# A change to a kernel

A Trainium2 kernel in Tile. Each change is traced through the code before it is run; then its result is given, and at the end why.

## The inputs

From the reference program:

~~~python
D_MODEL = 1024
BATCH = 1
SEQ = 256
DEPTH = 1
N_FOX_HEADS = 8
FOX_HEAD_DIM = 64
FOX_WIDTH = N_FOX_HEADS * FOX_HEAD_DIM
N_DIFF_HEADS = 4
DIFF_QK_DIM = 64
DIFF_V_DIM = 2 * DIFF_QK_DIM
DIFF_QK_WIDTH = N_DIFF_HEADS * 2 * DIFF_QK_DIM
DIFF_WIDTH = N_DIFF_HEADS * DIFF_V_DIM
MIX_WIDTH = FOX_WIDTH + DIFF_WIDTH
IN_SIZES = (FOX_WIDTH, FOX_WIDTH, FOX_WIDTH, N_FOX_HEADS,
            DIFF_QK_WIDTH, DIFF_QK_WIDTH, DIFF_WIDTH)
IN_WIDTH = sum(IN_SIZES)
IN_SPLITS = tuple(int(v) for v in np.cumsum(IN_SIZES)[:-1])
ROPE_THETA = 500000.0
ROPE_DIM = DIFF_QK_DIM // 4
D_FF = 2816
FFN_RESIDUAL_WEIGHT = 0.5
Q_BLOCK = 128
RMS_EPS = 1e-6
DEPTH_2 = 2
HEAD_DIM = 64
ROT_DIM = HEAD_DIM // 4
NORM_EPS = 1e-6
SB_HEADS = 4
NSA_HEADS = 8
NSA_GROUPS = 2
NSA_HPG = NSA_HEADS // NSA_GROUPS
NSA_CMP_LEN = 32
NSA_CMP_STRIDE = 16
NSA_CMP_HIDDEN = 2 * HEAD_DIM
NSA_SEL_LEN = 64
NSA_SEL_N = 16
NSA_WINDOW = 512
NSA_FORCED_SCORE = 1.0e4
DSA_HEADS = 4
DSA_IDX_HEADS = 8
def setup_inputs(seed=0):
    out = dict(first_inputs(seed))
    for name, value in second_inputs(seed + 1).items():
        if name != "x":
            out[name + "_2"] = value
    return out
def setup_inputs(seed=0):
    import zlib
    import numpy as np
    out = dict(_drawn_inputs(seed))
    spreads = {}
    factors = {'ffn1_post_g': 3.334,
     'mix_post_g': 3.116,
     'fox_forget_b': 8.0,
     'diff_lambda_q1': 8.0,
     'diff_subln_g': 3.782,
     'ffn2_pre_g': 4.312,
     'ffn2_post_g': 5.721,
     'ffn1_norm_2': 5.329,
     'mix_norm_2': 3.568,
     'nsa_q_norm_2': 8.0,
     'nsa_k_norm_2': 8.0,
     'nsa_cmp_pe_2': 3.966,
     'dsa_q_norm_2': 8.0,
     'dsa_k_norm_2': 8.0,
     'ffn2_norm_2': 6.838}
    for name, (base, spread) in spreads.items():
        noise = np.random.default_rng([zlib.crc32(name.encode()), seed]).standard_normal(out[name].shape)
        drawn = base * np.exp(spread * noise) if base else spread * noise
        out[name] = jnp.asarray(drawn.astype(out[name].dtype))
    for name, factor in factors.items():
        out[name] = (out[name] * factor).astype(out[name].dtype)
    return out
~~~

## The kernel

This version passes the check below. Parts that the changes do not touch are left out, as marked.

~~~python
from contextlib import ExitStack
import numpy as np
import concourse.bass as bass
import concourse.tile as tile
from concourse import mybir
F32 = mybir.dt.float32
F32R = mybir.dt.float32r
BF = mybir.dt.bfloat16
AF = mybir.ActivationFunctionType
OP = mybir.AluOpType
AX = mybir.AxisListType
PSUM = bass.MemoryType.PSUM
P = 128
S = 256
D = 1024
FF = 2816
EPS = 1e-6
NEG = -(2.0 ** 100)
INV = -(2.0 ** 120)
MARK = -(2.0 ** 126)
THETA = 500000.0
RAW = 5
HILO = 5
TAIL = 4
_F32_COLS = [("ident", 128), ("ntriu", 128), ("negl", 128), ("neg1", 128), ("strict", 128),
             ("vis", 256), ("invis", 256), ("cos16", 2 * 16), ("sin16", 2 * 16),
             ("cos8", 2 * 8), ("sin8", 2 * 8), ("cosc", 16), ("sinc", 16),
             ("bmv", 8), ("bmk", 32), ("cval", 2)]
_BF_COLS = [("identb", 128), ("mask0", 512), ("mask1", 512), ("smask0", 512), ("smask1", 512),
            ("cmask", 256)]
def _offsets(cols):
    out, o = {}, 0
    for n, w in cols:
        out[n] = (o, w)
        o += w
    return out, o
F32_OFF, F32_W = _offsets(_F32_COLS)
BF_OFF, BF_W = _offsets(_BF_COLS)
def _rope_np(pos, rot):
    inv = (np.float32(THETA) ** (-np.arange(0, rot, 2, dtype=np.float32) / np.float32(rot))).astype(np.float32)
    ang = pos.astype(np.float32)[:, None] * inv[None, :]
    c, s = np.cos(ang).astype(np.float32), np.sin(ang).astype(np.float32)
    return np.concatenate([c, c], 1), np.concatenate([-s, s], 1)
def make_consts():
    import ml_dtypes
# ... lines 46 to 48 left out
    def f(n, v):
        o, w = F32_OFF[n]
        a[:, o:o + w] = np.asarray(v, np.float32).reshape(P, w)
    def g(n, v):
        o, w = BF_OFF[n]
        b[:, o:o + w] = np.asarray(v, np.float32).reshape(P, w)
# ... lines 55 to 69 left out
    slot = i % 16
# ... lines 71 to 84 left out
    g("mask1", np.concatenate([z, m] * 2, 1))
    sm = np.where(lt, 0.0, NEG)
    g("smask0", np.concatenate([sm, z] * 2, 1))
    g("smask1", np.concatenate([sm] * 4, 1))
    ok = (np.arange(16)[None, None, :] * 16 + 31 <= t[:, :, None])
    ok[:, :, 15] = False
    cm = np.where(ok, 0.0, NEG)
    g("cmask", np.repeat(cm[:, :, None, :], 8, axis=2))
    sel = np.zeros((8, 8, P), np.float32)
    for q in range(8):
        sel[q, q] = 1.0
    return {"const_f": a, "const_b": b.astype(ml_dtypes.bfloat16), "const_sel": sel.reshape(8, 8 * P)}
class K:
    def __init__(self, ctx, tc, d):
        self.tc, self.nc, self.d = tc, tc.nc, d
        nc = self.nc
        pool = lambda n, b=1, **k: ctx.enter_context(tc.tile_pool(name=n, bufs=b, **k))
        self.cpool = pool("const")
        self.wpool = pool("w", 4)
        self.gpool = pool("gain", 2)
        self.spool = pool("scr", 2)
        self.xpool = pool("xT", 1)
        self.small = pool("small", 6)
        self.psum = pool("ps", 1, space=PSUM)
        self.n = 0
        self.x = []
        for t in range(2):
            xt = self.cpool.tile([P, D], F32, name=f"x{t}")
            nc.sync.dma_start(out=xt, in_=d["x"][0, t * P:(t + 1) * P, :])
            self.x.append(xt)
        cf = self.cpool.tile([P, F32_W], F32, name="cf")
        cb = self.cpool.tile([P, BF_W], BF, name="cb")
# ... lines 117 to 121 left out
        self.mhalf = self.cpool.tile([P, 8], F32, name="mhalf")
        nc.vector.memset(self.mhalf, -0.5)
    def nm(self, s):
        self.n += 1
        return f"{s}_{self.n}"
    def tile(self, pool, shape, tag, dt=F32, bufs=None):
        kw = {} if bufs is None else {"bufs": bufs}
        return pool.tile(shape, dt, tag=tag, name=self.nm(tag), **kw)
    def mm(self, shape=(P, 512)):
        return self.tile(self.psum, list(shape), "mm", bufs=4)
    def po(self, shape=(P, 512)):
        return self.tile(self.psum, list(shape), "po", bufs=2)
    def tp(self, shape=(P, 4, P)):
        return self.tile(self.psum, list(shape), "tp", bufs=2)
    def sm(self, w, tag="sm"):
        return self.tile(self.small, [P, w], f"{tag}{w}")
    def load(self, w, r0, nk, c0, n):
        nc = self.nc
        raw = self.tile(self.wpool, [P, nk, n], "raw", bufs=RAW)
        nc.sync.dma_start(out=raw, in_=w[r0:r0 + nk * P, c0:c0 + n].rearrange("(k p) n -> p k n", p=P))
        hi = self.tile(self.wpool, [P, nk, n], "hi", F32R, bufs=HILO)
        lo = self.tile(self.wpool, [P, nk, n], "lo", F32R, bufs=HILO)
        nc.scalar.copy(hi, raw)
        nc.vector.tensor_sub(lo, raw, hi.bitcast(F32))
        return hi, lo
    def wtiles(self, w, r0, nk, c0, n):
        step = max(1, 1024 // n)
        for k0 in range(0, nk, step):
            m = min(step, nk - k0)
            hi, lo = self.load(w, r0 + k0 * P, m, c0, n)
            yield k0, [(hi[:, k], lo[:, k]) for k in range(m)]
    def mm3(self, out, xh, xl, wh, wl, first, last):
        nc = self.nc
        nc.tensor.matmul(out, xh, wh, start=first, stop=False)
        nc.tensor.matmul(out, xh, wl, start=False, stop=False)
        nc.tensor.matmul(out, xl, wh, start=False, stop=last)
    def rsqrt(self, out, ss, scale, eps, w=1):
        nc = self.nc
        nc.vector.tensor_scalar(out=out, in0=ss, scalar1=scale, scalar2=eps, op0=OP.mult, op1=OP.add)
        nc.gpsimd.tensor_tensor(out=out, in0=out, in1=self.mhalf[:, :w], op=OP.pow)
    def gain(self, g, scale=None):
        t = self.tile(self.gpool, [P, D], "gain")
        self.nc.gpsimd.dma_start(out=t, in_=g.partition_broadcast(P))
        return t
    def split_T(self, src, hi, lo, k0=0):
        nc = self.nc
        n = src.shape[1] // P
        p = self.tp([P, n, P])
        for i in range(n):
            nc.tensor.transpose(p[:, i], src[:, i * P:(i + 1) * P], self.ident)
        nc.scalar.copy(hi[:, k0:k0 + n], p)
        nc.vector.tensor_sub(lo[:, k0:k0 + n], p, hi[:, k0:k0 + n].bitcast(F32))
    def prenorm(self, t, g):
        nc = self.nc
        xg = self.tile(self.spool, [P, D], "xg", bufs=1)
        hi = self.tile(self.xpool, [P, 8, P], f"xh{t}", F32R)
        lo = self.tile(self.xpool, [P, 8, P], f"xl{t}", F32R)
# ... lines 179 to 182 left out
        junk = self.tile(self.spool, [P, D], "junk", bufs=1)
        ss = self.sm(1, "ss")
        nc.scalar.activation(junk, self.x[t], AF.Square, accum_out=ss)
        rs = self.sm(1, "rs")
        self.rsqrt(rs, ss, 1.0 / D, EPS)
        return hi, lo, rs
    def prenorms(self, gd):
        g = self.gain(gd)
        return [self.prenorm(t, g) for t in range(2)]
    def finish(self, t, ps, weight, post):
        nc = self.nc
        if post is None:
            for h in range(2):
                c = slice(512 * h, 512 * h + 512)
                nc.vector.scalar_tensor_tensor(out=self.x[t][:, c], in0=ps[h], scalar=weight,
                                               in1=self.x[t][:, c], op0=OP.mult, op1=OP.add)
            return
        ss = self.sm(2, "ss")
        junk = self.tile(self.spool, [P, D], "junk", bufs=1)
        for h in range(2):
            nc.scalar.activation(junk[:, 512 * h:512 * h + 512], ps[h], AF.Square, accum_out=ss[:, h:h + 1])
        s1 = self.sm(1, "s1")
        nc.vector.tensor_add(s1, ss[:, 0:1], ss[:, 1:2])
        rs = self.sm(1, "rs")
        self.rsqrt(rs, s1, 1.0 / (D * weight * weight), EPS / (weight * weight))
        tmp = self.tile(self.spool, [P, D], "xg", bufs=1)
        for h in range(2):
            c = slice(512 * h, 512 * h + 512)
            nc.vector.scalar_tensor_tensor(out=tmp[:, c], in0=ps[h], scalar=rs, in1=post[:, c],
                                           op0=OP.mult, op1=OP.mult)
            nc.vector.tensor_add(self.x[t][:, c], self.x[t][:, c], tmp[:, c])
    def ffn(self, gd, wg, gc0, wu, uc0, wd, postd):
        nc, tc = self.nc, self.tc
        xs = self.prenorms(gd)
        post = self.gain(postd) if postd is not None else None
        with tc.tile_pool(name=self.nm("ffn"), bufs=1) as fp:
            aT = [[], []]
            pend = []
            def flush():
                for t, a, ahi, alo in pend:
                    self.split_T(a, ahi, alo)
                pend.clear()
            for c0 in range(0, FF, 512):
                n = min(512, FF - c0)
                ps = {}
                for name, w, base in (("g", wg, gc0), ("u", wu, uc0)):
                    for t in range(2):
                        ps[name, t] = self.mm((P, n)) if name == "g" else self.po((P, n))
                    for k0, ws in self.wtiles(w, 0, 8, base + c0, n):
                        for t in range(2):
                            for k, (wh, wl) in enumerate(ws):
                                self.mm3(ps[name, t], xs[t][0][:, k0 + k], xs[t][1][:, k0 + k],
                                         wh, wl, k0 + k == 0, k0 + k == 7)
                    if name == "g":
                        flush()
                for t in range(2):
                    sg = self.tile(fp, [P, n], "sg", bufs=2)
                    nc.scalar.activation(sg, ps["g", t], AF.Silu, scale=xs[t][2])
                    a = self.tile(fp, [P, n], "a", bufs=2)
                    nc.vector.scalar_tensor_tensor(out=a, in0=ps["u", t], scalar=xs[t][2], in1=sg,
                                                   op0=OP.mult, op1=OP.mult)
                    ahi = self.tile(fp, [P, n // P, P], f"ah{c0}_{t}", F32R)
                    alo = self.tile(fp, [P, n // P, P], f"al{c0}_{t}", F32R)
                    for k in range(n // P):
                        aT[t].append((ahi[:, k], alo[:, k]))
                    pend.append((t, a, ahi, alo))
            flush()
            self.out_proj(wd, range(FF // P), lambda t, k: aT[t][k], 0.5, post)
    def accs(self):
        return [[self.mm(), self.mm()], [self.po(), self.po()]]
    def small_gain(self, pool, g, reps, tag):
        n = g.shape[0]
        t = self.tile(pool, [P, reps, n], tag)
        self.nc.gpsimd.dma_start(out=t, in_=bass.AP(tensor=g.tensor, offset=g.offset,
                                                    ap=[[0, P], [0, reps], [1, n]]))
        return t
    def proj(self, xs, w, c0, n, evac, mk=None):
        mk = mk or self.mm
        ps = [mk((P, n)) for _ in range(2)]
        for k0, ws in self.wtiles(w, 0, 8, c0, n):
            for t in range(2):
                for k, (wh, wl) in enumerate(ws):
                    self.mm3(ps[t], xs[t][0][:, k0 + k], xs[t][1][:, k0 + k], wh, wl,
                             k0 + k == 0, k0 + k == 7)
        for t in range(2):
            evac(t, ps[t])
    def scaled(self, out, src, s):
        self.nc.scalar.activation(out, src, AF.Copy, scale=s)
    def rope(self, x, cos, sin, half):
        nc = self.nc
        g, nd = x.shape[1], 2 * half
        a = self.tile(self.small, [P, g, nd], "ropea", bufs=2)
        b = self.tile(self.small, [P, g, nd], "ropeb", bufs=2)
        bc = lambda v: v[:, None, :].to_broadcast([P, g, v.shape[1]])
        nc.vector.tensor_mul(b[:, :, :half], x[:, :, half:nd], bc(sin[:, :half]))
        nc.vector.tensor_mul(b[:, :, half:], x[:, :, :half], bc(sin[:, half:]))
        nc.vector.tensor_mul(a, x[:, :, :nd], bc(cos))
        nc.vector.tensor_add(x[:, :, :nd], a, b)
    def head_norm(self, x, g):
        nc = self.nc
        G, n = x.shape[1], x.shape[2]
        sq = self.tile(self.spool, [P, G, n], "junk", bufs=1)
        nc.scalar.activation(sq, x, AF.Square)
        ss = self.sm(G, "hs")
        nc.vector.tensor_reduce(out=ss, in_=sq, axis=AX.X, op=OP.add)
        rs = self.sm(G, "hr")
        self.rsqrt(rs, ss, 1.0 / n, EPS, G)
        nc.vector.tensor_mul(x, x, rs[:, :, None].to_broadcast([P, G, n]))
        nc.vector.tensor_mul(x, x, g)
    def transposes(self, srcs, dst):
        p = self.tp([P, len(srcs), P])
        for i, s in enumerate(srcs):
            self.nc.tensor.transpose(p[:, i], s, self.ident)
        self.evac(dst, p)
        return p
    def evac(self, dst, p):
        self.ev = getattr(self, "ev", 0) + 1
        if self.ev % 2:
            self.nc.scalar.copy(dst, p)
        else:
            self.nc.vector.tensor_copy(dst, p)
    def softmax_banks(self, pool, t, banks, qk, mask, scale, tag, extra=None, bufs=3):
# ... lines 305 to 307 left out
        for heads in banks:
            nh = len(heads)
            sc = self.mm((P, nh, nk))
            nc.tensor.matmul(sc.rearrange("p h k -> p (h k)"), self.cb["identb"], mask(nh * nk),
                             start=True, stop=False)
            if extra is not None:
                for i, h in enumerate(heads):
                    extra(h, sc[:, i], nk)
# ... lines 316 to 321 left out
        for heads, sc in zip(banks, scs):
            nh = len(heads)
            mx = self.sm(nh, "mx")
            nc.vector.tensor_reduce(out=mx, in_=sc, axis=AX.X, op=OP.max)
            nb = self.sm(nh, "nb")
            nc.vector.tensor_scalar(out=nb, in0=mx, scalar1=-scale, scalar2=None, op0=OP.mult)
            pt = self.tile(pool, [P, nh, nk], "P" + tag, bufs=bufs)
            den = self.sm(nh, "den")
            for i in range(nh):
                nc.scalar.activation(pt[:, i], sc[:, i], AF.Exp, bias=nb[:, i:i + 1], scale=scale,
                                     accum_out=den[:, i:i + 1])
            out.append((heads, pt, den))
        return out
    def mask_causal(self, t):
        return lambda w: self.cb["mask0" if t == 0 else "mask1"][:, :w]
    def prob_T(self, pool, t, pt, tag, bufs=3):
        nh = pt.shape[1]
        PT = self.tile(pool, [P, nh * (t + 1), P], "PT" + tag, bufs=bufs)
        self.transposes([pt[:, i, b * P:(b + 1) * P] for i in range(nh) for b in range(t + 1)], PT)
        return PT
    def pv(self, out, PT, i, t, v):
        for b in range(t + 1):
            self.nc.tensor.matmul(out, PT[:, i * (t + 1) + b], v(b), start=b == 0, stop=b == t)
    def recip(self, src, w, tag):
        r = self.sm(w, tag)
        self.nc.vector.reciprocal(r, src)
        return r
    def mixer1(self):
        nc, tc, d = self.nc, self.tc, self.d
        xs = self.prenorms(d["mix_pre_g"][0])
        post = self.gain(d["mix_post_g"][0])
        w = d["w_in"][0]
        with tc.tile_pool(name="mix1", bufs=1) as mp:
            T = lambda shape, tag, bufs=1, dt=F32: self.tile(mp, shape, tag, dt, bufs)
            sel = T([8, 8 * P], "sel")
            nc.gpsimd.dma_start(out=sel, in_=d["const_sel"])
            gsub = self.small_gain(mp, d["diff_subln_g"][0], 4, "gsub")
            fb = self.small_gain(mp, d["fox_forget_b"][0], 1, "fb")[:, 0]
            lv = T([P, 4, 64], "lv")
            for i, n in enumerate(("q1", "k1", "q2", "k2")):
                nc.gpsimd.dma_start(out=lv[:, i], in_=d["diff_lambda_" + n][0].partition_broadcast(P))
            lp = T([P, 2, 64], "lp")
            nc.vector.tensor_mul(lp, lv[:, 0::2], lv[:, 1::2])
            ls = self.sm(2, "ls")
            nc.vector.tensor_reduce(out=ls, in_=lp, axis=AX.X, op=OP.add)
            le = self.sm(2, "le")
            nc.scalar.activation(le, ls, AF.Exp)
            nlam = T([P, 1], "nlam")
            nc.vector.tensor_sub(nlam, le[:, 1:2], le[:, 0:1])
            nc.vector.tensor_scalar(out=nlam, in0=nlam, scalar1=-0.2, scalar2=None, op0=OP.add)
            def qk_evac(dst, roped):
                def f(t, ps):
                    tok = T([P, 512], "tok", 4)
                    self.scaled(tok, ps, xs[t][2])
                    if roped:
                        self.rope(tok.rearrange("p (g d) -> p g d", d=64), self.c["cos16"][:, 16 * t:16 * t + 16],
                                  self.c["sin16"][:, 16 * t:16 * t + 16], 8)
                    self.transposes([tok[:, i * P:(i + 1) * P] for i in range(4)], dst[:, :, t * P:(t + 1) * P])
                return f
            def v_evac(dst):
                return lambda t, ps: self.scaled(dst[t], ps, xs[t][2])
            dv = [T([P, 512], f"dv{t}") for t in range(2)]
            fv = [T([P, 512], f"fv{t}") for t in range(2)]
# ... lines 385 to 390 left out
            for t in range(2):
                nh = 4 if t == 0 else 2
                ps = self.po((P, 4, P))
                for h0 in range(0, 4, nh):
                    banks = [[(h, s) for h in range(h0, h0 + nh)] for s in range(2)]
                    qk = lambda hs, t=t: (dqT[64 * hs[1]:64 * hs[1] + 64, hs[0], t * P:(t + 1) * P],
                                          dkT[64 * hs[1]:64 * hs[1] + 64, hs[0]])
                    (_, p1, den1), (_, p2, den2) = self.softmax_banks(mp, t, banks, qk, self.mask_causal(t),
                                                                      0.125, "")
                    r1 = self.recip(den1, nh, "r1")
# ... lines 401 to 407 left out
                    PT = self.prob_T(mp, t, p1, "")
                    for i in range(nh):
                        h = h0 + i
                        self.pv(ps[:, h], PT, i, t, lambda b, h=h: dv[b][:, h * P:(h + 1) * P])
                sq = self.tile(self.spool, [P, 4, P], "junk", bufs=1)
                nc.scalar.activation(sq, ps, AF.Square)
                ss = self.sm(4, "hs")
                nc.vector.tensor_reduce(out=ss, in_=sq, axis=AX.X, op=OP.add)
                rs = self.sm(4, "hr")
                self.rsqrt(rs, ss, 1.0 / (P * 0.8 * 0.8), EPS / (0.8 * 0.8), 4)
                o = T([P, 4, P], "o", 2)
                nc.vector.tensor_mul(o, ps, rs[:, :, None].to_broadcast([P, 4, P]))
                nc.vector.tensor_mul(o, o, gsub)
                oT[t, 1] = (T([P, 4, P], f"oh{t}", 1, F32R), T([P, 4, P], f"ol{t}", 1, F32R))
# ... lines 422 to 425 left out
            def fg_evac(t, ps):
                g = self.sm(8, "fg")
                nc.vector.scalar_tensor_tensor(out=g, in0=ps, scalar=xs[t][2], in1=fb, op0=OP.mult, op1=OP.add)
                e = self.sm(8, "fe")
                nc.scalar.activation(e, g, AF.Abs)
                nc.scalar.activation(e, e, AF.Exp, scale=-1.0)
                nc.scalar.activation(e, e, AF.Ln, bias=1.0)
                l = T([P, 8], f"lf{t}")
                nc.vector.scalar_tensor_tensor(out=l, in0=g, scalar=0.0, in1=e, op0=OP.min, op1=OP.subtract)
                nc.vector.tensor_scalar(out=l, in0=l, scalar1=8.0, scalar2=None, op0=OP.mult)
                lf.append(l)
# ... lines 437 to 446 left out
            def decay(h, out, nk):
                nc.tensor.matmul(out, sel[:, h * P:(h + 1) * P], cT[:, :nk], start=False, stop=False)
            for t in range(2):
# ... lines 450 to 452 left out
                for h0 in range(0, 4, nh):
# ... lines 454 to 456 left out
                    for heads, pt, den in self.softmax_banks(mp, t, banks, qk, self.mask_causal(t), 0.125,
                                                             "", decay):
                        nc.vector.reciprocal(rd[:, heads[0]:heads[-1] + 1:2], den)
                        PT = self.prob_T(mp, t, pt, "")
                        for i, h in enumerate(heads):
                            self.pv(ps[:, h], PT, i, t, lambda b, h=h: fv[b][:, h * 64:(h + 1) * 64])
                o = T([P, 8, 64], "o", 2)
                nc.vector.tensor_mul(o, ps, rd[:, :, None].to_broadcast([P, 8, 64]))
                oT[t, 0] = (self.tile(self.xpool, [P, 4, P], f"xh{t}", F32R), self.tile(self.xpool, [P, 4, P], f"xl{t}", F32R))
                self.split_T(o.rearrange("p h d -> p (h d)"), *oT[t, 0])
            self.out_proj(d["w_out"][0], [4, 5, 6, 7, 0, 1, 2, 3],
                          lambda t, k: tuple(v[:, k % 4] for v in oT[t, k // 4]), 1.0, post)
    def out_proj(self, w, order, lhs, weight, post):
        acc = self.accs()
        tail = []
        order = list(order)
        for i, kt in enumerate(order):
            wh, wl = self.load(w, kt * P, 1, 0, D)
            for t in range(2):
                for h in range(2):
                    def f(t=t, h=h, kt=kt, i=i, wh=wh, wl=wl):
                        xh, xl = lhs(t, kt)
                        self.mm3(acc[t][h], xh, xl, wh[:, 0, 512 * h:512 * h + 512],
                                 wl[:, 0, 512 * h:512 * h + 512], i == 0, i == len(order) - 1)
                    if i >= len(order) - TAIL and t == 1:
                        tail.append(f)
                    else:
                        f()
        for f in tail:
            f()
        for t in range(2):
            self.finish(t, acc[t], weight, post)
    def mixer2(self, l):
        nc, tc, d = self.nc, self.tc, self.d
        G = lambda n: d[n + "_2"][l]
# ... lines 492 to 494 left out
        with ExitStack() as outer:
            mp = outer.enter_context(tc.tile_pool(name=f"mix2_{l}", bufs=1))
            T = lambda shape, tag, bufs=1, dt=F32: self.tile(mp, shape, tag, dt, bufs)
            toks = [slice(0, P), slice(P, S)]
            cs = lambda t, n: (c["cos%d" % n][:, n * t:n * t + n], c["sin%d" % n][:, n * t:n * t + n])
            gA = T([P, 5, 64], "gA")
            nc.gpsimd.dma_start(out=gA[:, 0:4], in_=self.rep(G("dsa_q_norm"), 4))
# ... lines 502 to 514 left out
            peT = T([P, 32], "peT")
            p = self.tp([P, 32])
            nc.tensor.transpose(p, pe, self.ident[:32, :32])
            nc.vector.tensor_copy(peT, p)
            rs8, rsh = [], []
            for t in range(2):
                a = T([P, 1], f"rs8_{t}")
                nc.vector.tensor_scalar(out=a, in0=xs[t][2], scalar1=0.125, scalar2=None, op0=OP.mult)
                b = T([P, 1], f"rsh_{t}")
                nc.vector.tensor_scalar(out=b, in0=xs[t][2], scalar1=0.5, scalar2=None, op0=OP.mult)
                rs8.append(a)
                rsh.append(b)
            inner = ExitStack()
            ip = inner.enter_context(tc.tile_pool(name=f"mix2i_{l}", bufs=1))
            I = lambda shape, tag, bufs=1, dt=F32: self.tile(ip, shape, tag, dt, bufs)
            iT = I([P, 3, S], "iT")
            wi = [I([P, 8], f"wi{t}") for t in range(2)]
            def idx_evac(t, ps):
                tok = T([P, 296], "tok", 3)
                self.scaled(tok, ps, xs[t][2])
                self.rope(tok[:, :288].rearrange("p (g d) -> p g d", d=32), *cs(t, 8), 4)
                nc.vector.tensor_scalar(out=wi[t], in0=tok[:, 288:296], scalar1=0.0625, scalar2=None, op0=OP.mult)
                kd = I([P, 4, 32], "ikd", 2)
                nc.vector.tensor_copy(kd, tok[:, 256:288][:, None, :].to_broadcast([P, 4, 32]))
                self.transposes([tok[:, 0:P], tok[:, P:2 * P], kd.rearrange("p r d -> p (r d)")], iT[:, :, toks[t]])
            self.proj(xs, w, 2456, 296, idx_evac)
            dT = T([P, 3, S], "dT")
            dv = [T([P, 64], f"dv{t}") for t in range(2)]
            gate = [T([P, 24], f"ngate{t}") for t in range(2)]
            def dsa_evac(t, ps):
                tok = T([P, 408], "tok", 3)
                self.scaled(tok, ps, xs[t][2])
                nc.vector.tensor_copy(dv[t], tok[:, 344:408])
                self.sigmoid(gate[t], tok[:, 0:24])
                qk = tok[:, 24:344].rearrange("p (g d) -> p g d", d=64)
                self.head_norm(qk, gA)
                self.rope(qk, *cs(t, 16), 8)
                kd = I([P, 2, 64], "dkd", 2)
                nc.vector.tensor_copy(kd, tok[:, 280:344][:, None, :].to_broadcast([P, 2, 64]))
                self.transposes([tok[:, 24:152], tok[:, 152:280], kd.rearrange("p r d -> p (r d)")], dT[:, :, toks[t]])
            self.proj(xs, w, 2048, 408, dsa_evac)
            M = []
            for t in range(2):
                nk = P * (t + 1)
                vis, invis = c["vis"][:, S - nk:], c["invis"][:, S - nk:]
                acc = I([P, nk], f"iacc{t}")
                lgs = [self.mm((P, 2, nk)) for _ in range(4)]
                first = True
                for r in range(2):
                    for b in range(4):
                        bs = slice(32 * b, 32 * b + 32)
                        nc.tensor.matmul(lgs[b][:, r], iT[bs, r, toks[t]], iT[bs, 2, :nk], start=True, stop=True)
                for b in range(4):
                    rl = I([P, 2, nk], "rl", 2)
                    nc.scalar.activation(rl, lgs[b], AF.Relu)
                    for r in range(2):
                        h = 4 * r + b
                        nc.vector.scalar_tensor_tensor(out=acc, in0=rl[:, r], scalar=wi[t][:, h:h + 1],
                                                       in1=invis if first else acc, op0=OP.mult, op1=OP.add)
                        first = False
                for r in range(8):
# ... lines 576 to 583 left out
            def sb_evac(t, ps):
                tok = T([P, 512], "tok", 3)
                self.scaled(tok[:, :256], ps[:, :256], rs8[t])
                self.scaled(tok[:, 256:], ps[:, 256:], xs[t][2])
                self.transposes([tok[:, i * P:(i + 1) * P] for i in range(4)], sT[:, :, toks[t]])
            self.proj(xs, w, 0, 512, sb_evac)
            sbv = [T([P, 256], f"sbv{t}") for t in range(2)]
            self.proj(xs, w, 512, 256, lambda t, ps: self.scaled(sbv[t], ps, xs[t][2]))
            oa = [T([P, 256], f"oa{t}") for t in range(2)]
            po = self.po((P, 2, 4, 64))
            for s in range(2):
                hs = slice(64 * s, 64 * s + 64)
                nsp, zs = [], []
                for b in range(2):
# ... lines 598 to 604 left out
                    nc.scalar.activation(e, z, AF.Abs)
                    nc.scalar.activation(e, e, AF.Exp, scale=-1.0)
                    nc.scalar.activation(e, e, AF.Ln, bias=1.0)
                    sp = T([P, 2, n], "sp", 2)
# ... lines 609 to 612 left out
                    zs.append(zt)
                flat = lambda v: v.rearrange("p h k -> p (h k)")
                R = [self.mm((P, 2, S)), self.mm((P, 2, P))]
                nc.tensor.matmul(flat(R[0]), cb["identb"], cb["smask0"], start=True, stop=False)
# ... lines 617 to 623 left out
                for t in range(2):
                    for r in range(2):
                        h = 2 * r + s
                        v = lambda b: sbv[b][:, 64 * h:64 * h + 64]
                        nc.tensor.matmul(po[:, t, h], zs[0][:, r, toks[t]], v(0), start=True, stop=t == 0)
                        if t == 1:
                            nc.tensor.matmul(po[:, t, h], zs[1][:, r], v(1), start=False, stop=True)
            for t in range(2):
                self.evac(oa[t].rearrange("p (h d) -> p h d", d=64), po[:, t])
            XS = I([P, 4, S], "XS")
            nc.gpsimd.memset(XS[64:, :, S - 1:], 0.0)
            sel = [T([P, 4, 64], f"selk{t}") for t in range(2)]
            vS = [T([P, 2, P], f"vS{t}") for t in range(2)]
            def c_evac(t, ps):
                dup = I([P, 4, 2, 64], "dup", 2)
                self.scaled(dup, ps[:, :256].rearrange("p (g d) -> p g d", d=64)[:, :, None, :]
                            .to_broadcast([P, 4, 2, 64]), xs[t][2])
                self.scaled(sel[t][:, 0:2], ps[:, 256:384].rearrange("p (g d) -> p g d", d=64), xs[t][2])
                self.scaled(vS[t][:, 0], ps[:, 384:512], xs[t][2])
                p = self.tp((P, 4, P))
                for i in range(4):
                    nc.tensor.transpose(p[:, i], dup[:, i].rearrange("p r d -> p (r d)"), self.ident)
                nc.vector.tensor_copy(XS[:64, :, toks[t]], p[:64])
                if t == 0:
                    nc.scalar.copy(XS[64:, :, 0:P - 1], p[64:, :, 1:])
                else:
                    nc.scalar.copy(XS[64:, :, P - 1:S - 1], p[64:])
            self.proj(xs, w, 1280, 512, c_evac)
            w1 = []
            for v in range(2):
                w1.append([])
                for a in range(2):
                    u = self.tile(self.wpool, [P, 8, P], "raw", bufs=RAW)
                    nc.sync.dma_start(out=u, in_=G("nsa_cmp_w1")[v, 1024 * a:1024 * a + 1024]
                                      .rearrange("(m p) h -> p m h", p=P))
                    w1[v] += [u[:, m] for m in range(8)]
            kT = T([P, 2, S], "kT")
            def s_evac(t, ps):
                self.scaled(sel[t][:, 2:4], ps[:, 0:128].rearrange("p (g d) -> p g d", d=64), xs[t][2])
                self.scaled(vS[t][:, 1], ps[:, 128:256], xs[t][2])
                self.head_norm(sel[t], gS)
                self.rope(sel[t], *cs(t, 16), 8)
                self.transposes([sel[t][:, 2 * i:2 * i + 2].rearrange("p g d -> p (g d)") for i in range(2)],
                                kT[:, :, toks[t]])
            self.proj(xs, w, 1792, 256, s_evac)
            kcT = T([P, 32], "kcT")
            vcW = T([P, 8, 64], "vcW")
            for v in range(2):
# ... lines 672 to 681 left out
                for m in range(16):
                    nc.tensor.matmul(hp, w1[v][m], op[:, m].rearrange("p g c -> p (g c)"),
                                     start=m == 0, stop=m == 15)
                sg = self.sm(32, "csg")
                self.sigmoid(sg, hp)
                hid = I([P, 4, 32], "hid", 2)
# ... lines 688 to 691 left out
                if v == 0:
# ... lines 693 to 695 left out
                    self.rope(kc, c["cosc"], c["sinc"], 8)
                    kd = I([32, 2, 64], "kcd")
                    nc.vector.tensor_copy(kd, kc[:32].to_broadcast([32, 2, 64]))
                    p = self.tp((P, 32))
                    nc.tensor.transpose(p, kd.rearrange("p r d -> p (r d)"), self.ident[:32, :32])
                    nc.vector.tensor_mul(kcT, p, c["bmk"])
                else:
                    nc.vector.tensor_mul(vcW, cp[:, None, :].to_broadcast([P, 8, 64]),
                                         c["bmv"][:, :, None].to_broadcast([P, 8, 64]))
            nqT = T([P, 4, S], "nqT")
            def nq_evac(t, ps):
                tok = T([P, 4, 2, 64], "tok", 3)
                self.scaled(tok, ps.rearrange("p (g j d) -> p j g d", g=2, j=4), xs[t][2])
                q = tok.rearrange("p j g d -> p (j g) d")
                self.head_norm(q, gQ[:, None, :].to_broadcast([P, 8, 64]))
                self.rope(q, *cs(t, 16), 8)
                self.transposes([tok[:, j].rearrange("p g d -> p (g d)") for j in range(4)], nqT[:, :, toks[t]])
            self.proj(xs, w, 768, 512, nq_evac)
            inner.close()
            lp = outer.enter_context(tc.tile_pool(name=f"mix2l_{l}", bufs=1))
            L = lambda shape, tag, bufs=1, dt=F32: self.tile(lp, shape, tag, dt, bufs)
            oc = [L([P, 256], f"oc{t}") for t in range(2)]
            for t in range(2):
                po = self.po((P, 4, 64))
                qk = lambda h, t=t: (dT[64 * (h % 2):64 * (h % 2) + 64, h // 2, toks[t]],
                                     dT[64 * (h % 2):64 * (h % 2) + 64, 2])
                mask = lambda n, t=t: M[t][:, None, :].to_broadcast([P, 2, P * (t + 1)])
                rd = T([P, 4], "rdc", 2)
                for heads, pt, den in self.softmax_banks(mp, t, [[0, 2], [1, 3]], qk, mask, 0.125, ""):
                    nc.vector.reciprocal(rd[:, heads[0]:heads[-1] + 1:2], den)
                    PT = self.prob_T(lp, t, pt, "c", 2)
                    for i, h in enumerate(heads):
                        self.pv(po[:, h], PT, i, t, lambda b: dv[b])
                nc.vector.tensor_mul(oc[t].rearrange("p (h d) -> p h d", d=64), po,
                                     rd[:, :, None].to_broadcast([P, 4, 64]))
            ob = []
            for t in range(2):
# ... lines 733 to 737 left out
                s3 = sc.rearrange("p (h k) -> p h k", k=16)
                mx = self.sm(8, "mx")
                nc.vector.tensor_reduce(out=mx, in_=s3, axis=AX.X, op=OP.max)
                pc = L([P, 8, 16], "pc", 2)
                nc.vector.tensor_sub(pc, s3, mx[:, :, None].to_broadcast([P, 8, 16]))
                nc.scalar.activation(pc, pc, AF.Exp, scale=0.125)
                den = self.sm(8, "den")
                nc.vector.tensor_reduce(out=den, in_=pc, axis=AX.X, op=OP.add)
                rd = T([P, 2, 4], "rdb", 2)
# ... lines 747 to 758 left out
            for t in range(2):
                gt = gate[t].rearrange("p (h b) -> p h b", b=3)
                nh = 4 if t == 0 else 2
                for br in range(2):
                    po = self.po((P, 8, 64))
                    rd = T([P, 8], "rdb2", 2)
                    for j0 in range(0, 4, nh):
                        banks = [[4 * g + j for j in range(j0, j0 + nh)] for g in range(2)]
                        qk = lambda h, t=t, br=br: (nqT[64 * (h // 4):64 * (h // 4) + 64, h % 4, toks[t]],
                                                    kT[64 * (h // 4):64 * (h // 4) + 64, br])
                        for heads, pt, den in self.softmax_banks(mp, t, banks, qk, self.mask_causal(t), 0.125, ""):
                            nc.vector.reciprocal(rd[:, heads[0]:heads[-1] + 1], den)
                            PT = self.prob_T(lp, t, pt, "")
                            for i, h in enumerate(heads):
                                self.pv(po[:, h], PT, i, t, lambda b, h=h: vS[b][:, br, 64 * (h // 4):64 * (h // 4) + 64])
                    nc.vector.tensor_mul(rd, rd, gt[:, :, 1 + br])
                    tmp = L([P, 8, 64], "obt", 1)
                    nc.vector.tensor_mul(tmp, po, rd[:, :, None].to_broadcast([P, 8, 64]))
                    nc.vector.tensor_add(ob[t], ob[t], tmp)
            mg = [self.tile(self.spool, [P, D], n, bufs=1) for n in ("xg", "junk")]
            order = [("c", 2, 2, oc), ("a", 0, 2, oa), ("b", 1, 4, ob)]
            for bi, (name, gi, nk, o) in enumerate(order):
                gl = [L([P, D], "gl", 3) for t in range(2)]
                for h in range(2):
                    self.proj(xs, G("w_gate"), gi * D + 512 * h, 512,
                              lambda t, ps, h=h: self.scaled(gl[t][:, 512 * h:512 * h + 512], ps, rsh[t]))
                oT = []
                for t in range(2):
                    src = o[t] if nk == 2 else o[t].rearrange("p h d -> p (h d)")
                    if nk == 2:
                        hi, lo = L([P, nk, P], "oTh", 2, F32R), L([P, nk, P], "oTl", 2, F32R)
                    else:
                        hi, lo = L([P, nk, P], "PT", 3, F32R), T([P, nk, P], "P", 3, F32R)
                    self.split_T(src, hi, lo)
# ... lines 793 to 800 left out
                for t in range(2):
                    for h in range(2):
                        cc = slice(512 * h, 512 * h + 512)
                        nc.scalar.activation(gl[t][:, cc], gl[t][:, cc], AF.Tanh)
                        dst = mg[t][:, cc] if bi == 0 else gl[t][:, cc]
                        nc.vector.scalar_tensor_tensor(out=dst, in0=gl[t][:, cc], scalar=1.0, in1=acc[t][h],
                                                       op0=OP.add, op1=OP.mult)
# ... lines 808 to 810 left out
            for t in range(2):
                hi = self.tile(self.xpool, [P, 8, P], f"xh{t}", F32R)
                lo = self.tile(self.xpool, [P, 8, P], f"xl{t}", F32R)
                for h in range(2):
                    self.split_T(mg[t][:, 512 * h:512 * h + 512], hi, lo, 4 * h)
                mT.append((hi, lo))
            self.out_proj(G("w_out"), range(8), lambda t, k: (mT[t][0][:, k], mT[t][1][:, k]), 0.5, None)
    def rep(self, g, reps):
        return bass.AP(tensor=g.tensor, offset=g.offset, ap=[[0, P], [0, reps], [1, g.shape[0]]])
    def sigmoid(self, out, x):
        nc = self.nc
        nc.vector.tensor_scalar(out=out, in0=x, scalar1=-80.0, scalar2=None, op0=OP.max)
        nc.scalar.activation(out, out, AF.Exp, scale=-1.0)
        nc.vector.tensor_scalar(out=out, in0=out, scalar1=1.0, scalar2=None, op0=OP.add)
        nc.vector.reciprocal(out, out)
def kern(tc, d, out):
    nc = tc.nc
    with ExitStack() as ctx:
        k = K(ctx, tc, d)
        for f in ("ffn1", "mix", "ffn2"):
# ... lines 831 to 844 left out
_INS = [
# ... lines 846 to 852 left out
_OUTS = [((1, 256, 1024), "float32")]
def kernel(**inputs):
# ... lines 855 to 860 left out
    for name, a in given.items():
        arrays[f"in_{name}_dram"] = a
        d[name] = nc.dram_tensor(f"in_{name}_dram", a.shape, mybir.dt.from_np(a.dtype), kind="ExternalInput").ap()
    shape, dtype = _OUTS[0]
    out = nc.dram_tensor("out_0_dram", shape, mybir.dt.from_np(np.dtype(dtype)), kind="ExternalOutput").ap()
# ... lines 866 to 870 left out
~~~

## The check

Each version is built for the chip and then run in the instruction-level simulator with its race detector on. The run must end, and the outputs must be finite and agree with the reference within bounds. A version can fail by a data race, a semaphore race, a deadlock, NaN or inf, wrong values, a read of memory that it has not written, or a refusal by the build. The simulator fills memory that was never written with NaN and refuses most reads of bytes that still belong to an earlier tile. Tile gives a tile its slot at its first write; tiles of one tag take their slots in the order in which the code first writes them, while other ready work may be reordered; a deadlock over slots is found when the kernel is built.

## Change 1, to the kernel above

~~~diff
--- before.py
+++ after.py
@@ -19,8 +19,8 @@
 INV = -(2.0 ** 120)
 MARK = -(2.0 ** 126)
 THETA = 500000.0
-RAW = 5
-HILO = 5
+RAW = 4
+HILO = 4
 TAIL = 4
 _F32_COLS = [("ident", 128), ("ntriu", 128), ("negl", 128), ("neg1", 128), ("strict", 128),
              ("vis", 256), ("invis", 256), ("cos16", 2 * 16), ("sin16", 2 * 16),
@@ -134,7 +134,9 @@
     def tp(self, shape=(P, 4, P)):
         return self.tile(self.psum, list(shape), "tp", bufs=2)
     def sm(self, w, tag="sm"):
-        return self.tile(self.small, [P, w], f"{tag}{w}")
+        if tag == "rs":
+            return self.tile(self.small, [P, w], tag)
+        return self.tile(self.small, [P, 32 if w > 8 else 8], "sm32" if w > 8 else "sm", bufs=2 if w > 8 else 24)[:, :w]
     def load(self, w, r0, nk, c0, n):
         nc = self.nc
         raw = self.tile(self.wpool, [P, nk, n], "raw", bufs=RAW)
@@ -524,9 +526,8 @@
                 nc.vector.tensor_scalar(out=b, in0=xs[t][2], scalar1=0.5, scalar2=None, op0=OP.mult)
                 rs8.append(a)
                 rsh.append(b)
-            inner = ExitStack()
-            ip = inner.enter_context(tc.tile_pool(name=f"mix2i_{l}", bufs=1))
-            I = lambda shape, tag, bufs=1, dt=F32: self.tile(ip, shape, tag, dt, bufs)
+            I = L = T
+            lp = mp
             iT = I([P, 3, S], "iT")
             wi = [I([P, 8], f"wi{t}") for t in range(2)]
             def idx_evac(t, ps):
@@ -635,7 +636,7 @@
             sel = [T([P, 4, 64], f"selk{t}") for t in range(2)]
             vS = [T([P, 2, P], f"vS{t}") for t in range(2)]
             def c_evac(t, ps):
-                dup = I([P, 4, 2, 64], "dup", 2)
+                dup = I([P, 4, 2, 64], "tok", 3)
                 self.scaled(dup, ps[:, :256].rearrange("p (g d) -> p g d", d=64)[:, :, None, :]
                             .to_broadcast([P, 4, 2, 64]), xs[t][2])
                 self.scaled(sel[t][:, 0:2], ps[:, 256:384].rearrange("p (g d) -> p g d", d=64), xs[t][2])
@@ -711,9 +712,6 @@
                 self.rope(q, *cs(t, 16), 8)
                 self.transposes([tok[:, j].rearrange("p g d -> p (g d)") for j in range(4)], nqT[:, :, toks[t]])
             self.proj(xs, w, 768, 512, nq_evac)
-            inner.close()
-            lp = outer.enter_context(tc.tile_pool(name=f"mix2l_{l}", bufs=1))
-            L = lambda shape, tag, bufs=1, dt=F32: self.tile(lp, shape, tag, dt, bufs)
             oc = [L([P, 256], f"oc{t}") for t in range(2)]
             for t in range(2):
                 po = self.po((P, 4, 64))
~~~

### Trace

1. The diff, hunk by hunk.
   - `RAW` and `HILO` go from 5 to 4: slots of tags `raw`, `hi`, `lo` in pool `w`.
   - `sm`: tag `rs` keeps its own [P, w] tile with the pool's 6 slots. Every other small tile becomes a slice of an 8-wide `sm` (24 slots) or a 32-wide `sm32` (2 slots).
   - `I = L = T`, `lp = mp`: the inner pool `mix2i` is gone and its tags live in `mix2`.
   - `dup` moves from its own tag (2 slots) to `tok` (3 slots).
   - `inner.close()` and pool `mix2l` are removed, so the late tags live in `mix2` as well.

2. `HILO = 4` against `TAIL = 4` in `out_proj`. Can the deferred closures hold more slots than exist? For `range(8)`, `i >= len(order) - TAIL` holds for i = 4, 5, 6, 7. Each of these loads keeps its `hi` and `lo` until `for f in tail: f()`. That is four held pairs in four slots. Load 4 waits for pair 0, which `f()` reads at once for both t; load 7 waits for pair 3, also read at once. With FF the order has 22 entries and i = 18..21 are held. With four slots the tail runs, so four suffices exactly.

3. `RAW = 4` in ordinary loads. `raw` is read by `nc.scalar.copy(hi, raw)` and `nc.vector.tensor_sub(lo, raw, ...)`, then released. An ordinary load holds one slot briefly, so `proj` with n = 512 (step 2, four loads) rotates freely.

4. `raw` has another user, in `mixer2`: `u = self.tile(self.wpool, [P, 8, P], "raw", bufs=RAW)`, for v in 0..1 and a in 0..1. That makes four tiles, each 8 × 128 × 4 = 4096 bytes, all written by `dma_start` and stored in `w1`. Their readers are `nc.tensor.matmul(hp, w1[v][m], ...)` with m = 0..15, in the later loop `for v in range(2)`. Before, four of five slots were held and one remained. Now all four are held.

5. What asks for `raw` between the write of `w1` and its readers? `self.proj(xs, w, 1792, 256, s_evac)` does. Here n = 256, step = 1024 // 256 = 4, so there are two loads, k0 = 0 and 4. Load k0 = 0 first-writes a fifth `raw` tile after the four `w1` tiles in code order. It needs a slot that only the matmuls reading `w1` can free: for v = 0, tile a = 0 after m = 7, a = 1 after m = 15.

6. Can those `hp` matmuls run ahead of the projection? Their stationary data is `w1`, already landed. The moving operand `op` is made in left-out lines 672 to 681; `XS`, filled in `c_evac`, is the likely source. Data alone may not tie them to the 1792 projection. PSUM slots can: `proj` takes its two accumulators from `mk or self.mm`, tag `mm`, first written by that projection's matmuls. `s_evac` then calls `self.transposes`, whose tile is tag `tp`.
   - If `hp` has tag `mm`, its first write must follow the first writes of the projection's `ps`. Those need `hi`, which needs `raw`, which needs `w1` released, which needs `hp`. That closes a cycle.
   - If `hp` has tag `tp`, its first write must follow the transposes in `s_evac`, which need the finished projection. The cycle is the same.
   - If `hp` has tag `po`, nothing printed between ties it to the projection, and reordering could release v = 0's two slots, enough for both loads.
   The line that allocates `hp` is left out. In two of the three PSUM tags of this kernel the cycle holds. `mm` is what plain products use by default here, while `po` is used for accumulators paired with `mm`.

7. The old count supports the suspicion without proving it: five slots left one, and one is enough for two loads in turn, since each `raw` is released after its split. That no longer holds.

8. `sm`: do 24 shared slots hold up? `softmax_banks` takes `mx`, `nb`, `den` per bank, so six for two banks, and `den` is read soon after. `recip` adds a few. In the printed code no small tile stays live over 24 further allocations. The long-lived `xs[t][2]` is tag `rs`: two held, plus two in `finish`, in six slots. `sm32` serves `csg` at w = 32, read shortly after. `mx[:, :, None]` is now taken on a slice, as `bc` already does with `v[:, None, :]` on slices of `cos16`. Every width printed fits 8 or 32.

9. `dup` under `tok`: 4 × 2 × 64 = 512 floats, 2 KiB, equal to the largest `tok`. The third slot is available and `dup` dies after its four transposes. Nothing is held across.

10. Merged tags: the `I` names (`iT`, `wi0`, `ikd`, `dkd`, `iacc0`, `rl`, `XS`, `hid`, `kcd`) and the `L` names (`oc0`, `PTc`, `pc`, `PT`, `obt`, `gl`, `oTh`, `oTl`) do not meet in the printed lines, nor do they meet the printed `T` names. Without `inner.close()` the late tiles no longer reuse inner bytes, so the ordering that reuse required is not needed either.

11. Space: `w` shrinks by three slots of 4 KiB, 12 KiB. Against that the printed inner tags (`iT` 3 KiB, `rl` 4, `XS` 4, `ikd` and `dkd` 2, `iacc` 1.5, `hid` 1, `kcd` 0.5) now stand beside the late ones, about 16 KiB, plus unseen tiles. The small pool also shrinks. The Trainium skill's SBUF page gives about 208 KiB per partition; the total cannot be formed because several `mixer2` tiles are left out. A refusal for space stays possible.

12. Weighing. The strongest finding is steps 4 to 6: four held `w1` tiles fill all of `raw`, and the next projection in code order needs a fifth before the readers of `w1` come. It closes into a cycle unless `hp` sits in tag `po`, and the build would find it. Space is second. No race or wrong value was found. The forecast is a deadlock over the `raw` slots.

Verdict before the run: it deadlocks (chance of passing: 24 in 100).

### Result

The version deadlocked.

~~~text
DeadlockException: Deadlock detected!
Tile gain_2451_11233 (needed by I-11234, InstDMACopy from kernel.py::166) is waiting for a slot of tag 'gain' of pool 'gain' (bufs=2); all of that tag's slots are held by gain_1843_8281, gain_2147_9757.
Tile raw_1446_6614 (needed by I-6615, InstDMACopy from kernel.py::143) is waiting for a slot of tag 'raw' of pool 'w' (bufs=4); all of that tag's slots are held by raw_1439_6603, raw_1440_6605, raw_1441_6607, raw_1442_6609.
If the tiles on a line above must be live at the same time, raise bufs= for their tag or give some of them another tag.
  line 864, in kernel: with tile.TileContext(nc) as tc:
~~~

## Trying a fix

Steps 4 to 6 found it: raw_1439 to raw_1442 are the w1 tiles filling bufs=4, and raw_1446 is the first load of the 1792 projection. `RAW = 4` set it off. Loading each v's pair inside the reader loop keeps the saved slot and holds fewer tiles.

~~~diff
--- before.py
+++ after.py
@@ -652,11 +652,4 @@
             self.proj(xs, w, 1280, 512, c_evac)
             w1 = []
-            for v in range(2):
-                w1.append([])
-                for a in range(2):
-                    u = self.tile(self.wpool, [P, 8, P], "raw", bufs=RAW)
-                    nc.sync.dma_start(out=u, in_=G("nsa_cmp_w1")[v, 1024 * a:1024 * a + 1024]
-                                      .rearrange("(m p) h -> p m h", p=P))
-                    w1[v] += [u[:, m] for m in range(8)]
             kT = T([P, 2, S], "kT")
             def s_evac(t, ps):
@@ -671,4 +664,10 @@
             vcW = T([P, 8, 64], "vcW")
             for v in range(2):
+                w1.append([])
+                for a in range(2):
+                    u = self.tile(self.wpool, [P, 8, P], "raw", bufs=RAW)
+                    nc.sync.dma_start(out=u, in_=G("nsa_cmp_w1")[v, 1024 * a:1024 * a + 1024]
+                                      .rearrange("(m p) h -> p m h", p=P))
+                    w1[v] += [u[:, m] for m in range(8)]
                 op = I([P, 16, 2, 16], "cop", 2)
                 nc.gpsimd.memset(op, 0.0)
~~~

The 1792 projection now takes its two raw slots before any w1 tile is written. Each v then takes two slots, and its own matmuls free them without waiting for a later load. No pool grows. The left-out lines of that loop likely use w1 only for the current v. A slot fault elsewhere, hidden by this deadlock, is the remaining risk and is judged smaller than the chance of passing. Chance of passing: 76 in 100.

The patched version passed the check.

The run confirms that the patch cures the fault with `RAW = 4` kept; the patched version was not run on a chip. It gives up issuing the `w1` loads of both v ahead of the 1792 projection. "holds fewer tiles" is not assured: v = 1's pair may land while v = 0's is held, so four can still be live. The forecast guessed at left-out lines about `w1`, and the pass agrees.

## Why change 1 failed

Tiles of one tag are first written in code order, so tiles held for later readers must leave enough slots for the requests that the code makes before those readers, unless the readers can run ahead. One slot serves several requests where each releases it without waiting for the next. Here it did not; likely `hp` or its operand is tied to the projection, but the line that allocates `hp` is left out. With `RAW = 5` one slot was spare. The `gain` line is likely a consequence.

On a chip. The build stops while the instructions are being ordered, so no program exists and nothing reaches a chip.

The trace in hindsight. The forecast was right, and by the real cause. Steps 4 and 5 decided it.

Step 1 is loose: "Every other small tile becomes a slice" is untrue of `ropea` and `ropeb`, which call `self.tile(self.small, ...)` and are not touched.

Step 6 rested on the left-out allocation of `hp`; the result settles that the cycle closes, but not whether through a PSUM tag or through the operand `op`. Step 2's count of four held pairs stands. As to the space doubt in step 11, the patched version, whose pools and tags are the same, fits. The trace did not foresee the stalled `gain` line.

To carry over. When a tag's slot count is lowered, look for other users of that tag that hold several tiles at once, and check that enough slots remain for the requests that the code makes before those tiles are read, unless the readers can run ahead of these requests. One remaining slot is enough where each request releases it without waiting for the next.
